# A change to a kernel

A Trainium2 kernel in raw Bass. Each change is traced through the code before it is run; then its result is given, and at the end why.

## The inputs

From the reference program:

~~~python
D_MODEL = 1024
BATCH = 1
SEQ = 128
DEPTH = 2
DEC_BATCH = 1
DEC_SEQ = 128
PAST_LEN = 128
GRID_W = 64
GLA_HEADS = 4
GLA_DK = 64
GLA_DV = 128
GLA_KEY = GLA_HEADS * GLA_DK
GLA_VAL = GLA_HEADS * GLA_DV
GLA_GATE_RANK = 16
GLA_GATE_NORM = 16.0
GLA_CHUNK = 64
CONV_CH = 256
CONV_WIDTH = 31
NA_HEADS = 4
NA_HD = 64
NA_DIM = NA_HEADS * NA_HD
NA_WIN_ROWS = 8
NA_WIN_COLS = 16
NA_QBLOCK = 16
NA_KBLOCK = NA_QBLOCK + NA_WIN_COLS
MIX_WIDTH = GLA_VAL + CONV_CH + NA_DIM
IN_SPLITS = (GLA_KEY, GLA_KEY, GLA_VAL, GLA_VAL, 2 * GLA_GATE_RANK, 2 * CONV_CH, NA_DIM, NA_DIM, NA_DIM)
IN_WIDTH = 2 * GLA_KEY + 2 * GLA_VAL + 2 * GLA_GATE_RANK + 2 * CONV_CH + 3 * NA_DIM
N_EXPERTS = 64
TOP_K = 8
N_GROUPS = 8
TOPK_GROUPS = 4
EXPERT_DIM = 256
SHARED_DIM = 256
ROUTED_SCALE = 2.5
MOE_BLOCK = 128
EPS = 1e-6
kernel_name = 'hybrid_gla_conv_natten_moe_diffusion_step'
~~~

The reference program's inputs, by name, type and shape:

~~~text
x_prompt: float32 [1, 128, 1024]
x_sample: float32 [1, 128, 1024]
state_gla: float32 [1, 2, 2, 4, 64, 128]
cache_na_k: float32 [1, 2, 4, 128, 64]
cache_na_v: float32 [1, 2, 4, 128, 64]
c: float32 [1, 1024]
c_ctx: float32 [1024]
w_ada: float32 [2, 1024, 6144]
b_ada: float32 [2, 6144]
norm_mix: float32 [2, 1024]
norm_ffn: float32 [2, 1024]
w_in: float32 [2, 1024, 2848]
gla_w_gate: float32 [2, 2, 16, 256]
gla_b_gate: float32 [2, 2, 256]
gla_out_norm: float32 [2, 128]
conv_dw: float32 [2, 31, 256]
conv_dw_b: float32 [2, 256]
conv_ln_g: float32 [2, 256]
conv_ln_b: float32 [2, 256]
conv_pw: float32 [2, 256, 256]
na_q_norm: float32 [2, 64]
na_k_norm: float32 [2, 64]
na_rpb: float32 [2, 4, 15, 31]
w_out: float32 [2, 1024, 1024]
router_w: float32 [2, 1024, 64]
router_bias: float32 [2, 64]
exp_w_gate: float32 [2, 64, 1024, 256]
exp_w_up: float32 [2, 64, 1024, 256]
exp_w_down: float32 [2, 64, 256, 1024]
sh_w_gate: float32 [2, 1024, 256]
sh_w_up: float32 [2, 1024, 256]
sh_w_down: float32 [2, 256, 1024]
~~~

## The kernel

This version passes the check below. Parts that the changes do not touch are left out, as marked.

~~~python
import concourse.bass as bass
from concourse import mybir
F32 = mybir.dt.float32
BF16 = mybir.dt.bfloat16
ALU = mybir.AluOpType
ACT = mybir.ActivationFunctionType
AX = mybir.AxisListType
P = 128
D = 1024
KT = D // P
DEPTH = 2
STREAMS = 2
HEADS = 4
DK = 64
DV = 128
PAIRS = HEADS // 2
RANK = 16
CONV_CH = 256
TAPS = 31
HALO = TAPS // 2
GRID_W = 64
WIN_ROWS = 8
WIN_COLS = 16
RPB_COLS = 2 * WIN_COLS - 1
RPB_HEAD = (2 * WIN_ROWS - 1) * RPB_COLS
IN_WIDTH = 2848
EXPERTS = 64
GROUPS = 8
PER_GROUP = EXPERTS // GROUPS
TOP_K = 8
TOP_GROUPS = 4
FF = 256
ROUTED_SCALE = 2.5
EPS = 1e-6
LEVELS = 7
NEVER = -1e30
SLOTS = 4
SLOT = 3 * KT * FF
ADA_CHUNKS = 12
ADA_FIRST = 4
IN_CHUNKS = [(1536, 544), (0, 512), (512, 512), (2080, 768), (1024, 512)]
OUT_CHUNKS = 2
PRE_SLOTS = 3
C_ADA = len(IN_CHUNKS)
C_OUT = C_ADA + ADA_CHUNKS
C_SH = C_OUT + OUT_CHUNKS
PRE = C_SH + 1
ADA_LATER = ADA_CHUNKS - ADA_FIRST
ADA_EARLY = 5
ADA_GLA = 9
UNITS_IN = [(0, 0, 2 * RANK, True, None)] + [(0, 2 * RANK + P * j, P, True, None) for j in range(4)]
UNITS_IN += [(1, P * j, P, True, None) for j in range(4)]
UNITS_IN += [(2, 0, 512, False, st) for st in range(STREAMS)]
UNITS_IN += [(3, c0, w, False, st) for st in range(STREAMS) for c0, w in ((0, 512), (512, 256))]
UNITS_IN += [(4, 0, 512, False, st) for st in range(STREAMS)]
LAST_UNIT = [max(u for u, unit in enumerate(UNITS_IN) if unit[0] == c) for c in range(len(IN_CHUNKS))]
PROJ_BANKS = (2, 3, 6, 7)
STORES = 4
TILE = 32
WIDTHS = [(4,), (1, 1, 1, 1), (2, 2), (3, 1), (2, 2), (1, 1, 1, 1), (3, 1), (2, 2), (2, 2), (1, 1, 1, 1),
          (3, 1), (2, 2), (2, 2), (1, 1, 1, 1), (3, 1), (2, 2), (2, 2), (3, 1), (1, 1, 1, 1), (2, 2), (3, 1),
          (2, 1, 1), (2, 2), (3, 1), (2, 2), (1, 1, 1, 1)]
PASSES = len(WIDTHS)
WIDE = [sum(ws.count(w) for ws in WIDTHS) for w in range(5)]
def placed():
    at = {w: sum(WIDE[w + 1:]) for w in range(1, 5)}
    experts = []
    for ws in WIDTHS:
        first = 0
        experts.append([])
        for w in ws:
            experts[-1].append((at[w], first, w))
            at[w] += 1
            first += w
    return experts
PLACED = placed()
LOADED = [(p, r) for p, experts in enumerate(PLACED) for r, first, w in experts]
EXPERT_PASS = [p for p, r in LOADED]
assert sorted(r for p, r in LOADED) == list(range(EXPERTS)) and all(sum(ws) == P // TILE for ws in WIDTHS)
LEFT_ROUNDS = 2
R_DW, R_DWB, R_LNG, R_LNB, R_ON, R_QN, R_KN, R_END = 0, 31, 32, 33, 34, 35, 36, 37
SIGNALS = """x_loaded c_loaded const_set const_step matrices c_sig c_step first_in0 first_in1
first_in2 first_in3 first_done first_kept first_bias bias_next small_in vec_in norm_in attn_in shared_in chunk_in0 chunk_in1 chunk_in2
gate_in0 gate_in1 gate_in2 gate_in3 down_in0 down_in1 down_in2 down_in3 act_step dve_step ada_done ada_kept bias_in square_done var_ready
root_ready mod_shown h_ready hT_shown hT_ready vec_shown vec_ready proj_done proj_kept z_shown la_log la_ready
conv_sig tap conv_ready convT_shown ctok_ready convB_shown conv_neg cact_ready pw_shown cat_conv nq_ready
kco_ready nT_shown nT_ready bias_ready scores_shown max_ready p_exp p_ready pT_shown pT_ready pv_shown cat_na
gg_sig decay_shown E_ready X_ready pair_shown masked att_ready o_shown go_ready goT_shown cat_gla st_pre
st_exp kd_ready st_shown st_kept mix_shown x_mid logits_shown scored g2_shown g2_kept stored y_out hs1 hs2 hs3 ordered tables_shown
tables_kept sorted_shown order_ready
rest1 rest2 chosen_ready counted places sh_gu sh_silu sh_act sh_turned sh_kept sh_done G_ready
S_ready X_shown X_kept gu_done silu_done act_done turned turn_kept Y_shown Y_kept scattered left_in left_base left_hot left_G left_Xs
left_Xk left_gu left_silu left_act left_turned left_kept left_Ys left_Yk left_done""".split()
def rpb_window(rpb, layer, head, half):
    flat = rpb.rearrange("l h r c -> l (h r c)")
    first = head * RPB_HEAD + (WIN_ROWS - 2 + half) * RPB_COLS + (WIN_COLS - 1) - (GRID_W - 1)
    row = flat[layer, first:first + 1]
    ap = [list(d) for d in row.ap]
    return bass.AP(row.tensor, row.offset, [[1, GRID_W], [RPB_COLS, 2], [1, GRID_W]])
def expert_slot(e):
    return (e + 2) % SLOTS
def build(nc, A):
    def sb(name, shape, dt=F32):
        return nc.alloc_sbuf_tensor(name, shape, dt)
    s = {name: nc.alloc_semaphore(name) for name in SIGNALS}
    ring = sb("ring", [P, SLOTS, SLOT])
    x = sb("x", [P, STREAMS, D])
    ada = sb("ada", [P, ADA_CHUNKS, P])
    h = sb("h", [P, STREAMS, D])
    gbc = sb("gbc", [P, D])
    hT = sb("hT", [P, KT, STREAMS * P])
    mid = sb("mid", [P, 5120])
    qT = mid[:, 0:512].rearrange("p (a n) -> p a n", a=PAIRS)
    kT = mid[:, 512:1024].rearrange("p (a n) -> p a n", a=PAIRS)
    v = mid[:, 1024:2048].rearrange("p (s n) -> p s n", s=STREAMS)
    gg = mid[:, 2048:3072].rearrange("p (s n) -> p s n", s=STREAMS)
    la = mid[:, 3072:4096].rearrange("p (s a n) -> p s a n", s=STREAMS, a=2)
    ci = mid[:, 4096:5120].rearrange("p (a n) -> p a n", a=4)
    lrT = sb("lrT", [33, STREAMS * P])
    nax = sb("nax", [P, STREAMS, 3 * HEADS * DK])
    cat = sb("cat", [P, KT, STREAMS * P])
    sm = sb("sm", [P, 256])
    ident = sb("ident", [P, P])
    flip = sb("flip", [P, P])
    pick = sb("pick", [P, 4, STREAMS, P])
    mf = sb("mf", [P, LEVELS + 1, P])
    mb = sb("mb", [P, LEVELS + 1, P])
    suf = sb("suf", [P, 2, P])
    maskf = sb("maskf", [P, LEVELS + 1, P], BF16)
    maskb = sb("maskb", [P, LEVELS, P], BF16)
    maskr = sb("maskr", [P, P])
    tri8 = sb("tri8", [P, GROUPS, GROUPS])
    zero = sb("zero", [P, P])
    cs = sb("cs", [P, KT, 32])
    craw = sb("craw", [P, 3, 2, KT])
    vec = sb("vec", [R_END, CONV_CH])
    vecT = sb("vecT", [P, 2, R_END])
    wg = sb("wg", [33, 2 * HEADS * DK])
    s0 = sb("s0", [P, 2, HEADS, DV])
    gk = sb("gk", [P, DK])
    wpw = sb("wpw", [P, 2, CONV_CH])
    wr = sb("wr", [P, KT, EXPERTS])
    rbias = sb("rbias", [P, EXPERTS])
    hpad = sb("hpad", [P, 2, STREAMS, P + 2 * HALO])
    gate = sb("gate", [P, STREAMS, EXPERTS])
    ones = sb("ones", [P, P])
    wanted = sb("wanted", [P, LEFT_ROUNDS * P])
    caps = sb("caps", [P, EXPERTS])
    expert_no = sb("expert_no", [P, EXPERTS])
    class Scratch:
        def __init__(self, base):
            self.base, self.at = base, 0
        def take(self, n):
            self.at += n
            return self.base[:, self.at - n:self.at]
# ... lines 156 to 174 left out
    E = h[:, :, :].rearrange("p s (l n) -> p s l n", n=P)
    X = hT[:, :, :].rearrange("p k n -> p (k n)").rearrange("p (b l n) -> p b l n", b=2, n=P)
# ... lines 177 to 188 left out
    Y = hTf[:, 0:D]
    tmf = tm[:].rearrange("p l n -> p (l n)")
    G = [tmf[:, 128 * b:128 * (b + 1)].bitcast(BF16).rearrange("p (s n) -> p s n", s=STREAMS)
         for b in range(2)]
    S = tmf[:, 384:640].rearrange("p (s n) -> p s n", s=STREAMS)
# ... lines 194 to 196 left out
    biased = naf[:, 128:256].rearrange("p (s n) -> p s n", s=2)
    chosen = naf[:, 256:384].rearrange("p (s n) -> p s n", s=2)
    top = naf[:, 384:512].rearrange("p (s g n) -> p s g n", s=2, n=8)
    ties = naf[:, 1092:1220].rearrange("p (s g n) -> p s g n", s=2, n=8)
    beats = naf[:, 1220:1348].rearrange("p (s g n) -> p s g n", s=2, n=8)
    grp = naf[:, 640:656].rearrange("p (s g) -> p s g", s=2)
    place = naf[:, 700:828].rearrange("p (s e) -> p s e", s=2)
    load = naf[0:EXPERTS, 836:900]
    left_i = naf[0:EXPERTS, 900:964].bitcast(mybir.dt.int32)
    any_left = naf[0:EXPERTS, 692:693]
    any_left_i = naf[0:EXPERTS, 693:694].bitcast(mybir.dt.int32)
    own_load = naf[0:EXPERTS, 1092:1156]
    own_key = naf[0:EXPERTS, 1156:1220]
    keys = naf[0:EXPERTS, 1220:1284]
    order = naf[0:EXPERTS, 1284:1348]
    order_i = naf[0:EXPERTS, 1348:1412].bitcast(mybir.dt.int32)
    load_rank = naf[0:EXPERTS, 1412:1413]
    sel = naf[:, 964:1092].rearrange("p (s e) -> p s e", s=2)
    rank, best = (naf[:, at:at + 16].rearrange("p (s n) -> p s n", s=2) for at in (656, 672))
    tot = naf[:, 688:690]
    ps = nc.alloc_psum_tensor("ps", [P, 8, 512], F32)
    def bank(b, lo=0, hi=512):
        return ps[:, b, lo:hi]
    const_steps = [0]
    def step(ins):
        const_steps[0] += 1
        ins.then_inc(s["const_step"], 1)
    def steps_done(eng):
        eng.wait_ge(s["const_step"], const_steps[0])
    def keep(view, cond, fill, base, pattern, mult):
        step(nc.gpsimd.affine_select(out=view, in_=view, compare_op=cond, fill=fill, base=base,
                                     pattern=pattern, channel_multiplier=mult))
    def number(view, pattern, base=0, mult=0):
        step(nc.gpsimd.iota(view, pattern, base=base, channel_multiplier=mult,
                            allow_small_or_imprecise_dtypes=True))
    def halves(lv):
        w = P >> (lv + 1)
        return ([t[:, lv, :].rearrange("p (b a r) -> p b a r", a=2, r=w)[:, :, a, :]
                 for t in (mf, mb, maskf, maskb)] for a in range(2))
    def ada_product(w, out):
        for kt in range(KT):
            for c in range(4):
                last = nc.tensor.matmul(out[32 * c:32 * (c + 1), :], cs[:, kt, :], w[:, kt, P * c:P * (c + 1)],
                                        start=(kt == 0), stop=(kt == KT - 1))
        return last
    def ada_weights(slot):
        return ring[:, slot, 0:KT * 512].rearrange("p (k n) -> p k n", k=KT)
    def ada_columns(which, n):
        return A["w_ada"][which, :, 512 * n:512 * (n + 1)].rearrange("(p k) n -> p k n", k=KT)
    def load_bias(eng, which, lo, hi, sem):
        for c in range(4):
            eng.dma_start(ada[32 * c + 2:32 * c + 3, lo:hi, :],
                          A["b_ada"][bass.ds(which, 1), :].rearrange("l (n c m) -> l n c m", c=4, m=P)[:, lo:hi, c, :])\
               .then_inc(sem, 16)
    CONSTANTS = ((cs, 0.0), (ident, 0.0), (flip, 0.0), (pick, 0.0), (mf, 1.0), (mb, 1.0), (suf, 1.0), (maskf, 1.0),
                 (maskb, 1.0), (maskr, 0.0), (tri8, 1.0), (zero, 0.0), (s0, 0.0), (wg, 0.0), (lrT, 1.0), (hpad, 0.0),
                 (ones, 1.0)) + tuple(
                     (caps[:, sum(WIDE[w + 1:]):sum(WIDE[w:])], float(TILE * w)) for w in range(1, 5))
    first_in = [s["first_in0"], s["first_in1"], s["first_in2"], s["first_in3"]]
    with nc.Block() as block:
        @block.gpsimd
        def _(pool):
            number(wanted[:], [[1, LEFT_ROUNDS * P]])
            number(expert_no[:], [[0, EXPERTS]], mult=1)
            pool.wait_ge(s["const_set"], len(CONSTANTS))
            keep(ident[:], ALU.not_equal, 1.0, 0, [[-1, P]], 1)
            keep(flip[:], ALU.not_equal, 1.0, -(P - 1), [[1, P]], 1)
            for c in range(4):
                for st in range(STREAMS):
                    keep(pick[:, c, st, :], ALU.not_equal, 1.0, -(32 * c + st), [[0, P]], 1)
            keep(mf[:, LEVELS, :], ALU.is_ge, 0.0, 0, [[1, P]], -1)
            keep(mb[:, LEVELS, :], ALU.is_ge, 0.0, 0, [[-1, P]], 1)
            keep(suf[:, 0, :], ALU.is_ge, 0.0, -1, [[-1, P]], 1)
            keep(suf[:, 1, :], ALU.is_ge, 0.0, -1, [[1, P]], -1)
            step(nc.gpsimd.memset(maskf[:, LEVELS, :], 0.0))
            rows = [maskr[64 * half:64 * half + 64, :].rearrange("p (r k) -> p r k", k=GRID_W) for half in range(2)]
            for half in range(2):
                steps_done(pool)
                keep(rows[half][:, :, 0:48], ALU.is_ge, NEVER, -(GRID_W - 1 - 8), [[0, 2], [1, 48]], 1)
            steps_done(pool)
            keep(tri8[:], ALU.is_ge, 0.0, -1, [[1, GROUPS], [-1, GROUPS]], 0)
            steps_done(pool)
            for c in range(4):
                for st in range(STREAMS):
                    keep(pick[:, c, st, :], ALU.not_equal, 1.0, -(32 * c + 2), [[0, P]], 1)
            keep(maskf[:, LEVELS, :], ALU.not_equal, 2.0, 0, [[-1, P]], 1)
            for half in range(2):
                steps_done(pool)
                keep(rows[half][:, :, 16:64], ALU.is_ge, NEVER, GRID_W - 1 + 7 - 16, [[0, 2], [-1, 48]], -1)
            steps_done(pool)
        @block.sync
        def _(sp):
            sp.dma_start(craw[:, 0, 0, :], A["c_ctx"].rearrange("(p k) -> p k", k=KT)).then_inc(s["c_loaded"], 16)
            sp.dma_start(craw[:, 0, 1, :], A["c"][0].rearrange("(p k) -> p k", k=KT)).then_inc(s["c_loaded"], 16)
            for n in range(ADA_FIRST):
                sp.dma_start(ada_weights(n), ada_columns(0, n)).then_inc(first_in[n], 16)
            for st, name in ((0, "x_prompt"), (1, "x_sample")):
                sp.dma_start(x[:, st, :], A[name][0]).then_inc(s["x_loaded"], 16)
            sp.wait_ge(s["x_loaded"], 32)
        @block.tensor
        def _(pe):
            pe.wait_ge(s["c_step"], 1)
            for n in range(ADA_FIRST):
                pe.wait_ge(first_in[n], 16)
                ada_product(ada_weights(n), ps[:, n, 0:P]).then_inc(s["first_done"], 1)
        @block.scalar
        def _(act):
            act.wait_ge(s["c_loaded"], 32)
            nc.scalar.activation(craw[:, 1], craw[:, 0], ACT.Sigmoid).then_inc(s["c_sig"], 1)
            for n in range(ADA_FIRST):
                act.wait_ge(s["first_done"], n + 1)
                nc.scalar.copy(ada[:, n, :], ps[:, n, 0:P]).then_inc(s["first_kept"], 1)
            act.wait_ge(s["first_kept"], ADA_FIRST)
            load_bias(act, 0, 0, ADA_FIRST, s["first_bias"])
            act.wait_ge(s["first_bias"], 64)
        @block.vector
        def _(dve):
            for t, val in CONSTANTS:
                nc.vector.memset(t[:], val).then_inc(s["const_set"], 1)
            dve.wait_ge(s["c_sig"], 1)
            dve.wait_ge(s["const_set"], 1)
            nc.vector.tensor_tensor(cs[:, :, 0:2].rearrange("p k s -> p s k"), craw[:, 0], craw[:, 1],
                                    ALU.mult).then_inc(s["c_step"], 1)
    def dma_in(eng, out, in_, sem):
        eng.dma_start(out, in_).then_inc(sem, 16)
    def pre_slot(n):
        return n % PRE_SLOTS
    def pre_loaded(eng, n):
        eng.wait_ge(chunk_in[pre_slot(n)], 16 * (n // PRE_SLOTS + 1))
    def load_gate_up(eng, slot, weights, sem):
        for j, w in enumerate(weights):
            dma_in(eng, slot[:, KT * FF * j:KT * FF * (j + 1)].rearrange("p (k n) -> p k n", k=KT),
                   w.rearrange("(p k) n -> p k n", k=KT), sem)
    def load_down(eng, slot, w, sem):
        dma_in(eng, slot[:, 2 * KT * FF:SLOT].rearrange("p (j n) -> p j n", j=2),
               w.rearrange("(p j) n -> p j n", j=2), sem)
    def gate_up(slot, k):
        return slot[:, 0:2 * KT * FF].rearrange("p (a k n) -> p a k n", a=2, k=KT)[:, :, k, :]
    def down(slot, j, half):
        return slot[:, 2 * KT * FF:SLOT].rearrange("p (j n) -> p j n", j=2)[:, j, 512 * half:512 * (half + 1)]
    def chunk_used(eng, n):
        if n < C_ADA:
            eng.wait_ge(s["proj_done"], LAST_UNIT[n] + 1)
        elif n < C_OUT:
            eng.wait_ge(s["ada_done"], n - C_ADA + 1)
        elif n < C_SH:
            eng.wait_ge(s["mix_shown"], 2 * (n - C_OUT + 1))
        else:
            eng.wait_ge(s["sh_done"], STREAMS)
# ... lines 346 to 348 left out
    N_SMALL, N_VEC, N_ATTN = 18, 8, 2 * HEADS + 2
# ... lines 350 to 352 left out
    with nc.Block() as block:
# ... lines 354 to 411 left out
            def gate_up_free(k):
                slot = expert_slot(k)
                if k >= SLOTS:
                    sp.wait_ge(s["gu_done"], EXPERT_PASS[k - SLOTS] + 1)
                elif slot < PRE_SLOTS:
                    chunk_used(sp, max(n for n in range(PRE) if pre_slot(n) == slot))
                else:
                    sp.wait_ge(s["st_kept"], 1)
                    sp.wait_ge(s["go_ready"], STREAMS)
                    sp.wait_ge(s["stored"], 16 * STORES * (layer + 1))
# ... lines 422 to 436 left out
        def rsqrt_dve(dve, link, k, ss, v, r0, t, r, scale):
            nc.vector.tensor_scalar(v, ss, scale, EPS, ALU.mult, ALU.add).then_inc(s["var_ready"], 1)
            dve.wait_ge(s["root_ready"], k + 1)
            link(nc.vector.tensor_tensor(t, r0, r0, ALU.mult))
            link(nc.vector.tensor_tensor(t, t, v, ALU.mult))
            link(nc.vector.tensor_scalar(t, t, -0.5, 1.5, ALU.mult, ALU.add))
            link(nc.vector.tensor_tensor(r, r0, t, ALU.mult))
        def rsqrt_act(act, link, k, v, r0):
            act.wait_ge(s["var_ready"], k + 1)
            link(nc.scalar.activation(r0, v, ACT.Ln))
            nc.scalar.activation(r0, r0, ACT.Exp, scale=-0.5).then_inc(s["root_ready"], 1)
        def numbers(k, part):
            at, n = ((0, 2), (20, 16), (10, 2), (100, 4), (120, 4), (140, 2))[k]
            return sm[:, at + n * part:at + n * (part + 1)]
        N_IN, N_QK, N_CONV, N_GLA, N_FFN = 0, 1, 2, 3, 5
# ... lines 452 to 470 left out
        def ada_bank(m):
            return bank(m % 2 if m < ADA_EARLY else 4 + m % 2 if m < ADA_GLA else 5, 0, P)
        @block.tensor
        def _(pe):
            mm = nc.tensor.matmul
            def show(n, st, b):
                for c in range(4):
                    last = mm(bank(b, P * c, P * (c + 1)), pick[:, c, st, :], ada[:, n, :], start=True, stop=True)
                return last
            def modulation(k):
                for st in range(STREAMS):
                    for half in range(2):
                        show(6 * k + 2 + half, st, 4 * st + half)
                    for half in range(2):
                        last = show(6 * k + half, st, 4 * st + 2 + half)
                    last.then_inc(s["mod_shown"], 1)
            def turn_h(k):
                for st in range(STREAMS):
                    pe.wait_ge(s["h_ready"], STREAMS * k + st + 1)
                    ht = h[:, st, :].rearrange("t (p k) -> t k p", k=KT)
                    for kt in range(KT):
                        last = nc.tensor.transpose(bank(4 * st + kt // 4, P * (kt % 4), P * (kt % 4 + 1)),
                                                   ht[:, kt, :], ident[:])
                    last.then_inc(s["hT_shown"], 1)
            def ada_step(m):
                pre_loaded(pe, C_ADA + m)
                if m == 0:
                    pe.wait_ge(s["la_ready"], STREAMS)
                elif m == ADA_EARLY + 1:
                    pe.wait_ge(s["cat_conv"], 1)
                elif m > ADA_GLA:
                    pe.wait_ge(s["ada_kept"], m)
                elif m != ADA_EARLY and m > 1:
                    pe.wait_ge(s["ada_kept"], m - 1)
                ada_product(ada_weights(pre_slot(C_ADA + m)), ada_bank(m)).then_inc(s["ada_done"], 1)
# ... lines 506 to 609 left out
            def decays(g):
                st, a, dr = g // 4, g // 2 % 2, g % 2
                if g:
                    pe.wait_ge(s["E_ready"], g)
                m = (mf, mb)[dr]
                for b in range(2):
                    last = mm(bank(b), la[:, st, dr, P * a:P * (a + 1)],
                              m[:, 4 * b:4 * (b + 1), :].rearrange("p l n -> p (l n)"), start=True, stop=True)
                last.then_inc(s["decay_shown"], 1)
# ... lines 619 to 672 left out
            def mix(half, st, tiles):
                w = ada_weights(pre_slot(C_OUT + half))
                for kt in tiles:
                    last = mm(bank(PROJ_BANKS[2 * half + st]), cat[:, kt, P * st:P * (st + 1)], w[:, kt, :],
                              start=(kt == HEADS), stop=(kt == HEADS - 1))
                return last
# ... lines 679 to 744 left out
            def gather(X_bank, onehot, half):
                for k in range(KT // 2):
                    for st in range(STREAMS):
                        for part in range(3):
                            last = mm(bank(X_bank, P * k, P * (k + 1)), hs[:, part, st, KT // 2 * half + k, :],
                                      onehot[:, st],
                                      start=(st == 0 and part == 0), stop=(st == STREAMS - 1 and part == 2))
                return last
            def tiles(p):
                k0 = EXPERT_PASS.index(p)
                return [(TILE * (first + i), expert_slot(k0 + c))
                        for c, (r, first, w) in enumerate(PLACED[p]) for i in range(w)]
            def gate_up_pass(b, tiles):
                for kt in range(KT):
                    for first, slot in tiles:
                        last = mm(ps[first:first + TILE, 4, :], X_e[:, b, kt, first:first + TILE],
                                  gate_up(ring[:, slot, :], kt), start=(kt == 0), stop=(kt == KT - 1))
                return last
            def turn_weights():
                for st in range(STREAMS):
                    nc.tensor.transpose(bank(5, FF + P * st, FF + P * (st + 1)),
                                        S[:, st], ident[:])
            def turn_acts():
                a_in = acts[:, 0, :].rearrange("t (p j) -> t j p", j=2)
                for j in range(2):
                    last = nc.tensor.transpose(bank(5, P * j, P * (j + 1)), a_in[:, j, :], ident[:])
                return last
            def down_pass(tiles, half):
                for j in range(2):
                    for first, slot in tiles:
                        last = mm(ps[first:first + TILE, 7, :], turn[:, P * j + first:P * j + first + TILE],
                                  down(ring[:, slot, :], j, half), start=(j == 0), stop=(j == 1))
                return last
            def scatter():
                for st in range(STREAMS):
                    for half in range(2):
                        last = mm(bank(2 * st + half), turn[:, FF + P * st:FF + P * (st + 1)],
                                  Y[:, 512 * half:512 * (half + 1)], start=False, stop=False, skip_group_check=True)
                return last
# ... lines 784 to 799 left out
                                  start=False, stop=False, skip_group_check=True)
                last.then_inc(s["sh_done"], 1)
            for p in range(PASSES):
                q = p % 2
                used = [EXPERT_PASS.index(p) + c for c in range(len(PLACED[p]))]
                for k in used:
                    pe.wait_ge(gate_in[expert_slot(k)], 32 * (k // SLOTS + 1))
                pe.wait_ge(s["X_kept"], 2 * p + 2)
                gate_up_pass(q, tiles(p)).then_inc(s["gu_done"], 1)
                if p:
                    pe.wait_ge(s["Y_kept"], 2 * p)
                    scatter().then_inc(s["scattered"], 1)
                pe.wait_ge(s["S_ready"], p + 1)
                turn_weights()
                pe.wait_ge(s["act_done"], p + 1)
                turn_acts().then_inc(s["turned"], 1)
                if p + 1 < PASSES:
                    pe.wait_ge(s["G_ready"], p + 2)
                    gather(6, G[1 - q], 0).then_inc(s["X_shown"], 1)
                for k in used:
                    pe.wait_ge(down_in[expert_slot(k)], 16 * (k // SLOTS + 1))
                pe.wait_ge(s["turn_kept"], p + 1)
                down_pass(tiles(p), 0).then_inc(s["Y_shown"], 1)
                if p + 1 < PASSES:
                    pe.wait_ge(s["X_kept"], 2 * p + 3)
                    gather(6, G[1 - q], 1).then_inc(s["X_shown"], 1)
                pe.wait_ge(s["Y_kept"], 2 * p + 1)
                down_pass(tiles(p), 1).then_inc(s["Y_shown"], 1)
            pe.wait_ge(s["Y_kept"], 2 * PASSES)
            scatter().then_inc(s["scattered"], 1)
            left_any = pe.value_load(any_left_i[0:1, 0:1], min_val=0, max_val=STREAMS * P)
            with pe.If(left_any > 0):
                pe.wait_ge(s["scattered"], PASSES)
                pe.sem_inc(s["left_done"], 1)
                left_tiles = [(TILE * i, 0) for i in range(P // TILE)]
                with pe.Fori(0, EXPERTS) as k:
                    tokens = pe.value_load(left_i[0:1, bass.ds(k, 1)], min_val=0, max_val=STREAMS * P)
                    for r in range(LEFT_ROUNDS):
                        m = k * LEFT_ROUNDS + r + 1
                        with pe.If(tokens > P * r):
                            pe.wait_ge(s["left_G"], m)
                            gather(6, G[0], 0).then_inc(s["left_Xs"], 1)
                            turn_weights()
                            pe.wait_ge(s["left_Xk"], m * 2 - 1)
                            gather(6, G[0], 1).then_inc(s["left_Xs"], 1)
                            pe.wait_ge(s["left_Xk"], m * 2)
                            pe.wait_ge(s["left_in"], k * 48 + 48)
                            gate_up_pass(0, left_tiles).then_inc(s["left_gu"], 1)
                            pe.wait_ge(s["left_act"], m)
                            turn_acts().then_inc(s["left_turned"], 1)
                            pe.wait_ge(s["left_kept"], m)
                            down_pass(left_tiles, 0).then_inc(s["left_Ys"], 1)
                            pe.wait_ge(s["left_Yk"], m * 2 - 1)
                            down_pass(left_tiles, 1).then_inc(s["left_Ys"], 1)
                            pe.wait_ge(s["left_Yk"], m * 2)
                            scatter().then_inc(s["left_done"], 1)
                            pe.wait_ge(s["left_done"], m + 1)
                        with pe.Else():
                            for name, n in (("left_Xs", 2), ("left_gu", 1), ("left_turned", 1), ("left_Ys", 2),
                                            ("left_done", 1)):
                                pe.sem_inc(s[name], n)
        @block.scalar
        def _(act):
            count = [0]
            def link(ins):
                count[0] += 1
                ins.then_inc(s["act_step"], 1)
                act.wait_ge(s["act_step"], count[0])
            def two(b):
                return ps[:, b:b + 2, :].rearrange("p b n -> p (b n)")
            def squares(k):
                for st in range(STREAMS):
                    if k == N_FFN:
                        act.wait_ge(s["x_mid"], 3 + st)
                    last = nc.scalar.activation(h[:, st, :], x[:, st, :], ACT.Square,
                                                accum_out=numbers(k, 0)[:, st:st + 1])
                last.then_inc(s["square_done"], 1)
            def keep_hT(k):
                for st in range(STREAMS):
                    act.wait_ge(s["hT_shown"], STREAMS * k + st + 1)
                    nc.scalar.copy(hT[:, :, P * st:P * (st + 1)], two(4 * st).rearrange("p (k n) -> p k n", n=P))\
                      .then_inc(s["hT_ready"], 1)
            squares(0)
            rsqrt_act(act, link, N_IN, numbers(N_IN, 1), numbers(N_IN, 2))
            def keep_ada(m):
                act.wait_ge(s["ada_done"], m + 1)
                nc.scalar.copy(ada[:, (ADA_FIRST + m) % ADA_CHUNKS, :], ada_bank(m)).then_inc(s["ada_kept"], 1)
            keep_hT(0)
            for u, (c, c0, w, by_channel, st) in enumerate(UNITS_IN):
                act.wait_ge(s["proj_done"], u + 1)
                b = PROJ_BANKS[u % len(PROJ_BANKS)]
                wide = bank(b, 0, STREAMS * P)
                if u == 0:
                    last = nc.scalar.copy(lrT[0:2 * RANK, :], ps[0:2 * RANK, b, 0:STREAMS * P])
                elif c == 0:
                    last = nc.scalar.copy(ci[:, u - 1, :], wide)
                elif c == 1 and u < 7:
                    last = nc.scalar.mul(qT[:, u - 5, :], wide, float(DK) ** -0.5)
                elif c == 1:
                    last = nc.scalar.copy(kT[:, u - 7, :], wide)
                else:
                    last = nc.scalar.copy(((v, nax, gg)[c - 2])[:, st, c0:c0 + w], bank(b, 0, w))
                last.then_inc(s["proj_kept"], 1)
                if u == LAST_UNIT[3]:
                    rsqrt_act(act, link, N_QK, numbers(N_QK, 1), numbers(N_QK, 2))
                if u == 3:
                    act.wait_ge(s["vec_shown"], 1)
                    nc.scalar.copy(vecT[:], bank(5, 0, 2 * 64).rearrange("p (c r) -> p c r", c=2)[:, :, 0:R_END])\
                      .then_inc(s["vec_ready"], 1)
                if u == 4:
                    for st2 in range(STREAMS):
                        act.wait_ge(s["z_shown"], st2 + 1)
                        z = la[:, st2, :, :].rearrange("p a n -> p (a n)")
                        link(nc.scalar.activation(z, bank(st2), ACT.Abs))
                        link(nc.scalar.activation(z, z, ACT.Exp, scale=-1.0))
# ... lines 915 to 996 left out
                last = nc.scalar.copy(g2[:, st, :], two(4 * st))
            last.then_inc(s["g2_kept"], 1)
            for part, left, done in ((1, "rest1", "hs2"), (2, "rest2", "hs3")):
                for st in range(STREAMS):
                    act.wait_ge(s[left], st + 1)
                    nc.scalar.copy(hs[:, part, st], h[:, st, :].rearrange("t (n k) -> t k n", k=KT))\
                      .then_inc(s[done], 1)
            for st in range(STREAMS):
                if st == 1:
                    act.wait_ge(s["tables_shown"], 1)
                    nc.scalar.copy(tables, ps[0:EXPERTS, 6, :].rearrange("p (a n) -> p a n", a=4))\
                      .then_inc(s["tables_kept"], 1)
                act.wait_ge(s["sh_gu"], st + 1)
                nc.scalar.activation(silu[:, st, :], bank(4 + st, 0, FF), ACT.Silu).then_inc(s["sh_silu"], 1)
            def keep_X(b, half):
                return nc.scalar.copy(X_e[:, b, KT // 2 * half:KT // 2 * (half + 1), :],
                                      bank(6).rearrange("p (k n) -> p k n", n=P))
            act.wait_ge(s["X_shown"], 1)
            keep_X(0, 0).then_inc(s["X_kept"], 1)
            for st in range(STREAMS):
                act.wait_ge(s["sh_turned"], st + 1)
                nc.scalar.copy(sh_actT[:, st, :], bank(4 + st, 0, FF)).then_inc(s["sh_kept"], 1)
            act.wait_ge(s["X_shown"], 2)
            keep_X(0, 1).then_inc(s["X_kept"], 1)
            act.wait_ge(s["sh_done"], STREAMS)
            act.wait_ge(s["places"], 1)
            for p in range(PASSES):
                act.wait_ge(s["gu_done"], p + 1)
                act.wait_ge(s["sh_act"], STREAMS)
                nc.scalar.activation(silu[:, 0, :], bank(4, 0, FF), ACT.Silu).then_inc(s["silu_done"], 1)
                act.wait_ge(s["turned"], p + 1)
                nc.scalar.copy(turn, bank(5)).then_inc(s["turn_kept"], 1)
                if p + 1 < PASSES:
                    for half in range(2):
                        act.wait_ge(s["X_shown"], 2 * p + 3 + half)
                        keep_X(1 - p % 2, half).then_inc(s["X_kept"], 1)
            left_any = act.value_load(any_left_i[0:1, 0:1], min_val=0, max_val=STREAMS * P)
            with act.If(left_any > 0):
                with act.Fori(0, EXPERTS) as k:
                    tokens = act.value_load(left_i[0:1, bass.ds(k, 1)], min_val=0, max_val=STREAMS * P)
                    for r in range(LEFT_ROUNDS):
                        m = k * LEFT_ROUNDS + r + 1
                        with act.If(tokens > P * r):
                            act.wait_ge(s["left_done"], m)
                            if r == 0:
                                e = act.value_load(order_i[0:1, bass.ds(k, 1)], min_val=0, max_val=EXPERTS - 1)
                                load_gate_up(act, ring[:, 0, :],
                                             [A[w][layer, bass.ds(e, 1)][0] for w in ("exp_w_gate", "exp_w_up")],
                                             s["left_in"])
                                load_down(act, ring[:, 0, :], A["exp_w_down"][layer, bass.ds(e, 1)][0], s["left_in"])
                            for half in range(2):
                                act.wait_ge(s["left_Xs"], m * 2 - 1 + half)
                                keep_X(0, half).then_inc(s["left_Xk"], 1)
                            act.wait_ge(s["left_gu"], m)
                            nc.scalar.activation(silu[:, 0, :], bank(4, 0, FF), ACT.Silu).then_inc(s["left_silu"], 1)
                            act.wait_ge(s["left_turned"], m)
                            nc.scalar.copy(turn, bank(5)).then_inc(s["left_kept"], 1)
                        with act.Else():
                            for name, n in (("left_Xk", 2), ("left_silu", 1), ("left_kept", 1)):
                                act.sem_inc(s[name], n)
                            if r == 0:
                                act.sem_inc(s["left_in"], 48)
        @block.vector
        def _(dve):
            count = [0]
            def link(ins):
                count[0] += 1
                ins.then_inc(s["dve_step"], 1)
                dve.wait_ge(s["dve_step"], count[0])
            tt, ts, stt = nc.vector.tensor_tensor, nc.vector.tensor_scalar, nc.vector.scalar_tensor_tensor
            def two(b):
                return ps[:, b:b + 2, :].rearrange("p b n -> p (b n)")
            tmflat = tm[:].rearrange("p l n -> p (l n)")
            def modulate(k, norm):
                dve.wait_ge(s["square_done"], k + 1)
                rsqrt_dve(dve, link, norm, *[numbers(norm, j) for j in range(5)], 1.0 / D)
                dve.wait_ge(s["norm_in"], 16 * (k + 1))
                for st in range(STREAMS):
                    dve.wait_ge(s["mod_shown"], STREAMS * k + st + 1)
                    link(stt(out=tmflat, in0=two(4 * st), scalar=1.0, in1=gbc[:], op0=ALU.add, op1=ALU.mult))
                    link(stt(out=h[:, st, :], in0=x[:, st, :], scalar=numbers(norm, 4)[:, st:st + 1], in1=tmflat,
                             op0=ALU.mult, op1=ALU.mult))
                    tt(h[:, st, :], h[:, st, :], two(4 * st + 2), ALU.add).then_inc(s["h_ready"], 1)
            modulate(0, N_IN)
            for st in range(STREAMS):
                dve.wait_ge(s["la_log"], st + 1)
                z = la[:, st, :, :].rearrange("p a n -> p (a n)")
                link(stt(out=z, in0=bank(st), scalar=0.0, in1=z, op0=ALU.min, op1=ALU.subtract))
                ts(z, z, 1.0 / 16.0, None, ALU.mult).then_inc(s["la_ready"], 1)
            dve.wait_ge(s["conv_sig"], 1)
            for c in range(2):
                link(tt(hpad[:, c, :, HALO:HALO + P], ci[:, c, :].rearrange("p (s t) -> p s t", s=2),
                        csig[:, c, :].rearrange("p (s t) -> p s t", s=2), ALU.mult))
            dve.wait_ge(s["vec_ready"], 1)
            for t in range(TAPS):
                for c in range(2):
                    k = 2 * t + c
                    shifted = hpad[:, c, :, t:t + P]
                    wt = vecT[:, c, R_DW + t:R_DW + t + 1]
                    if t == 0:
                        ins = ts(cacc[:, c, :, :], shifted, wt, vecT[:, c, R_DWB:R_DWB + 1], ALU.mult, ALU.add)
                    else:
                        dve.wait_ge(s["tap"], k - 1)
                        ins = stt(out=cacc[:, c, :, :], in0=shifted, scalar=wt, in1=cacc[:, c, :, :],
                                  op0=ALU.mult, op1=ALU.add)
                    ins.then_inc(s["tap"], 1)
            dve.wait_ge(s["tap"], 2 * TAPS)
            nc.vector.memset(sm[:, 176:177], 0.0).then_inc(s["conv_ready"], 1)
            dve.wait_ge(s["proj_kept"], LAST_UNIT[3] + 1)
            dve.wait_ge(s["hT_ready"], STREAMS)
            link(tt(sq, nax[:, :, 0:512], nax[:, :, 0:512], ALU.mult))
            link(nc.vector.tensor_reduce(numbers(N_QK, 0), sq.rearrange("p s (g d) -> p (s g) d", d=DK), AX.X, ALU.add))
            rsqrt_dve(dve, link, N_QK, *[numbers(N_QK, j) for j in range(5)], 1.0 / DK)
            r = numbers(N_QK, 4)
            link(ts(r.rearrange("p (s g) -> p s g", s=2)[:, :, 0:HEADS], r.rearrange("p (s g) -> p s g", s=2)[:, :, 0:HEADS],
                    float(DK) ** -0.5, None, ALU.mult))
            for st in range(STREAMS):
                last = tt(nq[:, st, :].rearrange("p (g d) -> p g d", d=DK),
# ... lines 1115 to 1238 left out
            link(nc.vector.tensor_copy(own_load, ps[0:EXPERTS, 2, 192:192 + EXPERTS]))
            link(stt(out=own_key, in0=own_load, scalar=-float(EXPERTS), in1=expert_no[0:EXPERTS, :], op0=ALU.mult,
                     op1=ALU.add))
            link(ts(keys, ps[0:EXPERTS, 2, 128:128 + EXPERTS], -float(EXPERTS), None, ALU.mult))
            link(tt(keys, keys, wanted[0:EXPERTS, 0:EXPERTS], ALU.add))
            link(tt(keys, own_key, keys, ALU.is_gt))
# ... lines 1245 to 1248 left out
            link(nc.vector.tensor_copy(load, ps[0:EXPERTS, 7, 320:320 + EXPERTS]))
            link(tt(load, load, caps[0:EXPERTS, :], ALU.subtract))
            link(ts(load, load, 0.0, None, ALU.max))
            nc.vector.tensor_copy(left_i, load)
# ... lines 1253 to 1257 left out
            def runs(p):
                out = []
                for r, first, w in PLACED[p]:
                    if out and out[-1][0] + out[-1][3] == r and out[-1][2] == w:
                        out[-1][3] += 1
                    else:
                        out.append([r, first, w, 1])
                return [(r, TILE * first, TILE * w, n) for r, first, w, n in out]
            def spread(t, r, cap, n):
                return t[:, :, r:r + n].unsqueeze(3).broadcast_to([P, STREAMS, n, cap])
            def onehot(out, p):
                for r, first, cap, n in runs(p):
                    last = tt(out[:, :, first:first + n * cap].rearrange("p s (n c) -> p s n c", n=n),
                              wanted[:, 0:cap].unsqueeze(1).unsqueeze(1).broadcast_to([P, STREAMS, n, cap]),
                              spread(place, r, cap, n), ALU.is_equal)
                return last
            def weigh(hot, p):
                for r, first, cap, n in runs(p):
                    last = tt(S[:, :, first:first + n * cap].rearrange("p s (n c) -> p s n c", n=n),
                              hot[:, :, first:first + n * cap].rearrange("p s (n c) -> p s n c", n=n),
                              spread(gate, r, cap, n), ALU.mult)
                return last
            dve.wait_ge(s["places"], 1)
            onehot(G[0], 0).then_inc(s["G_ready"], 1)
            onehot(G[1], 1).then_inc(s["G_ready"], 1)
            dve.wait_ge(s["G_ready"], 1)
            weigh(G[0], 0).then_inc(s["S_ready"], 1)
            for st in range(STREAMS):
                dve.wait_ge(s["sh_silu"], st + 1)
                tt(acts[:, st, :], silu[:, st, :], bank(4 + st, FF, 2 * FF), ALU.mult).then_inc(s["sh_act"], 1)
            dve.wait_ge(s["sh_turned"], STREAMS)
            for p in range(PASSES):
                dve.wait_ge(s["silu_done"], p + 1)
                tt(acts[:, 0, :], silu[:, 0, :], bank(4, FF, 2 * FF), ALU.mult).then_inc(s["act_done"], 1)
                dve.wait_ge(s["Y_shown"], 2 * p + 1)
                nc.vector.tensor_copy(Y[:, 0:512], bank(7)).then_inc(s["Y_kept"], 1)
                if p + 1 < PASSES:
                    dve.wait_ge(s["G_ready"], p + 2)
                    weigh(G[(p + 1) % 2], p + 1).then_inc(s["S_ready"], 1)
                if p + 2 < PASSES:
                    dve.wait_ge(s["S_ready"], p + 1)
                    onehot(G[p % 2], p + 2).then_inc(s["G_ready"], 1)
                dve.wait_ge(s["Y_shown"], 2 * p + 2)
                nc.vector.tensor_copy(Y[:, 512:1024], bank(7)).then_inc(s["Y_kept"], 1)
            left_any = dve.value_load(any_left_i[0:1, 0:1], min_val=0, max_val=STREAMS * P)
            with dve.If(left_any > 0):
                tt(place, place, caps[:].unsqueeze(1).broadcast_to([P, STREAMS, EXPERTS]), ALU.subtract)\
                  .then_inc(s["left_base"], 1)
                dve.wait_ge(s["left_base"], 1)
                with dve.Fori(0, EXPERTS) as k:
                    tokens = dve.value_load(left_i[0:1, bass.ds(k, 1)], min_val=0, max_val=STREAMS * P)
                    for r in range(LEFT_ROUNDS):
                        m = k * LEFT_ROUNDS + r + 1
                        with dve.If(tokens > P * r):
                            dve.wait_ge(s["left_done"], m)
                            tt(G[0], wanted[:, P * r:P * (r + 1)].unsqueeze(1).broadcast_to([P, STREAMS, P]),
                               place[:, :, bass.ds(k, 1)].broadcast_to([P, STREAMS, P]), ALU.is_equal)\
                              .then_inc(s["left_hot"], 1)
                            dve.wait_ge(s["left_hot"], m)
                            tt(S, G[0], gate[:, :, bass.ds(k, 1)].broadcast_to([P, STREAMS, P]), ALU.mult)\
                              .then_inc(s["left_G"], 1)
                            dve.wait_ge(s["left_silu"], m)
                            tt(acts[:, 0, :], silu[:, 0, :], bank(4, FF, 2 * FF), ALU.mult).then_inc(s["left_act"], 1)
                            for half in range(2):
                                dve.wait_ge(s["left_Ys"], m * 2 - 1 + half)
                                nc.vector.tensor_copy(Y[:, 512 * half:512 * (half + 1)], bank(7))\
                                  .then_inc(s["left_Yk"], 1)
                        with dve.Else():
                            for name, n in (("left_hot", 1), ("left_G", 1), ("left_act", 1), ("left_Yk", 2)):
                                dve.sem_inc(s[name], n)
                dve.wait_ge(s["left_done"], LEFT_ROUNDS * EXPERTS + 1)
            dve.wait_ge(s["scattered"], PASSES)
            for st in range(STREAMS):
                link(tt(tmflat, two(2 * st), g2[:, st, :], ALU.mult))
                link(tt(x[:, st, :], x[:, st, :], tmflat, ALU.add))
        @block.gpsimd
        def _(pool):
            with pool.If(layer < 1):
                for lv in range(LEVELS):
                    w = P >> (lv + 1)
                    nb = P // (2 * w)
                    early, late = halves(lv)
                    blocks = [[-2 * w, nb], [0, w]]
                    keep(late[0], ALU.is_ge, 0.0, -w, blocks, 1)
                    keep(early[0], ALU.is_ge, 0.0, -1, [[-2 * w, nb], [-1, w]], 1)
                    keep(early[1], ALU.is_ge, 0.0, 0, [[-2 * w, nb], [-1, w]], 1)
                    keep(late[1], ALU.is_ge, 0.0, -w, blocks, 1)
                    keep(late[2], ALU.is_ge, 0.0, 0, blocks, 1)
                    step(nc.gpsimd.memset(early[2], 0.0))
                    keep(early[3], ALU.is_ge, 0.0, -w, blocks, 1)
                    step(nc.gpsimd.memset(late[3], 0.0))
                steps_done(pool)
                for lv in range(LEVELS):
                    w = P >> (lv + 1)
                    nb = P // (2 * w)
                    early, late = halves(lv)
                    blocks_up = [[2 * w, nb], [0, w]]
                    tok_up = [[2 * w, nb], [1, w]]
                    keep(late[0], ALU.is_ge, 0.0, w, tok_up, -1)
                    keep(early[0], ALU.is_ge, 0.0, w - 1, blocks_up, -1)
                    keep(early[1], ALU.is_ge, 0.0, w - 1, blocks_up, -1)
                    keep(late[1], ALU.is_ge, 0.0, w - 1, tok_up, -1)
                    keep(late[2], ALU.is_ge, 0.0, w - 1, blocks_up, -1)
                    keep(early[3], ALU.is_ge, 0.0, 2 * w - 1, blocks_up, -1)
                steps_done(pool)
                pool.sem_inc(s["matrices"], 1)
            with pool.Else():
                pool.sem_inc(s["matrices"], 1)
            pool.wait_ge(s["attn_in"], 16 * N_ATTN)
            nc.gpsimd.tensor_tensor(biasr, biasr, maskr[:].unsqueeze(1).broadcast_to([P, HEADS, P]), ALU.add)\
              .then_inc(s["bias_ready"], 1)
            pool.wait_ge(s["small_in"], 16 * N_SMALL)
            pool.wait_ge(s["nq_ready"], 1)
            nc.gpsimd.tensor_tensor(kco.rearrange("p (h d) -> p h d", h=HEADS),
                                    nq[:, 0, 256:512].rearrange("p (h d) -> p h d", h=HEADS),
                                    gk[:].unsqueeze(1).broadcast_to([P, HEADS, DK]), ALU.mult).then_inc(s["kco_ready"], 1)
            pool.wait_ge(s["kco_ready"], 1)
            dma_in(pool, A["new_cache_na_k"][0, layer].rearrange("h t d -> t h d"),
                   kco.rearrange("p (h d) -> p h d", h=HEADS), s["stored"])
            dma_in(pool, A["new_cache_na_v"][0, layer].rearrange("h t d -> t h d"),
                   nax[:, 0, 512:768].rearrange("p (h d) -> p h d", h=HEADS), s["stored"])
            pool.wait_ge(s["pv_shown"], 1)
            pool.wait_ge(s["X_ready"], 1)
            for g in range(1, 8):
                decayed(pool, nc.gpsimd.tensor_tensor, g)
# ... lines 1383 to 1396 left out
        def _(pool):
            for name in SIGNALS:
                if name not in ("stored", "const_step", "x_loaded", "c_sig", "c_step", "y_out", "c_loaded", "const_set",
                                "first_in0", "first_in1", "first_in2", "first_in3", "first_done", "first_kept",
                                "first_bias"):
                    pool.sem_clear(s[name])
# ... lines 1403 to 1405 left out
        def _(sp):
            sp.dma_start(A["y_prompt"][0], x[:, 0, :]).then_inc(s["y_out"], 16)
            sp.dma_start(A["y_sample"][0], x[:, 1, :]).then_inc(s["y_out"], 16)
            sp.wait_ge(s["y_out"], 32)
_INS = ["x_prompt", "x_sample", "state_gla", "cache_na_k", "cache_na_v", "c", "c_ctx", "w_ada", "b_ada", "norm_mix",
# ... lines 1411 to 1413 left out
_OUTS = [("y_prompt", (1, 128, 1024)), ("y_sample", (1, 128, 1024)), ("new_state_gla", (1, 2, 2, 4, 64, 128)),
         ("new_cache_na_k", (1, 2, 4, 128, 64)), ("new_cache_na_v", (1, 2, 4, 128, 64))]
def kernel(**inputs):
# ... lines 1417 to 1421 left out
    for name in _INS:
        a = _np.ascontiguousarray(inputs[name])
        arrays[f"in_{name}"] = a
        tensors[name] = nc.dram_tensor(f"in_{name}", a.shape, F32, kind="ExternalInput").ap()
    for name, shape in _OUTS:
        tensors[name] = nc.dram_tensor(f"out_{name}", shape, F32, kind="ExternalOutput").ap()
# ... lines 1428 to 1431 left out
~~~

## The check

Each version is built for the chip and then run in the instruction-level simulator with its race detector on. The run must end, and the outputs must be finite and agree with the reference within bounds. A version can fail by a data race, a semaphore race, a deadlock, NaN or inf, wrong values, a read of memory that it has not written, or a refusal by the build. The simulator fills memory that was never written with NaN and refuses most reads of bytes that still belong to an earlier tile.

## Change 1, to the kernel above

~~~diff
--- before.py
+++ after.py
@@ -57,9 +57,7 @@
 PROJ_BANKS = (2, 3, 6, 7)
 STORES = 4
 TILE = 32
-WIDTHS = [(4,), (1, 1, 1, 1), (2, 2), (3, 1), (2, 2), (1, 1, 1, 1), (3, 1), (2, 2), (2, 2), (1, 1, 1, 1),
-          (3, 1), (2, 2), (2, 2), (1, 1, 1, 1), (3, 1), (2, 2), (2, 2), (3, 1), (1, 1, 1, 1), (2, 2), (3, 1),
-          (2, 1, 1), (2, 2), (3, 1), (2, 2), (1, 1, 1, 1)]
+WIDTHS = [(3, 1), (2, 2), (1, 1, 1, 1)] * 8
 PASSES = len(WIDTHS)
 WIDE = [sum(ws.count(w) for ws in WIDTHS) for w in range(5)]
 def placed():
@@ -90,7 +88,7 @@
 tables_kept sorted_shown order_ready
 rest1 rest2 chosen_ready counted places sh_gu sh_silu sh_act sh_turned sh_kept sh_done G_ready
 S_ready X_shown X_kept gu_done silu_done act_done turned turn_kept Y_shown Y_kept scattered left_in left_base left_hot left_G left_Xs
-left_Xk left_gu left_silu left_act left_turned left_kept left_Ys left_Yk left_done""".split()
+left_Xk left_gu left_silu left_act left_turned left_kept left_Ys left_Yk left_done left_over""".split()
 def rpb_window(rpb, layer, head, half):
     flat = rpb.rearrange("l h r c -> l (h r c)")
     first = head * RPB_HEAD + (WIN_ROWS - 2 + half) * RPB_COLS + (WIN_COLS - 1) - (GRID_W - 1)
@@ -251,7 +249,7 @@
     CONSTANTS = ((cs, 0.0), (ident, 0.0), (flip, 0.0), (pick, 0.0), (mf, 1.0), (mb, 1.0), (suf, 1.0), (maskf, 1.0),
                  (maskb, 1.0), (maskr, 0.0), (tri8, 1.0), (zero, 0.0), (s0, 0.0), (wg, 0.0), (lrT, 1.0), (hpad, 0.0),
                  (ones, 1.0)) + tuple(
-                     (caps[:, sum(WIDE[w + 1:]):sum(WIDE[w:])], float(TILE * w)) for w in range(1, 5))
+                     (caps[:, sum(WIDE[w + 1:]):sum(WIDE[w:])], float(TILE * w)) for w in range(1, 5) if WIDE[w])
     first_in = [s["first_in0"], s["first_in1"], s["first_in2"], s["first_in3"]]
     with nc.Block() as block:
         @block.gpsimd
@@ -854,6 +852,7 @@
                             pe.wait_ge(s["left_Yk"], m * 2)
                             scatter().then_inc(s["left_done"], 1)
                             pe.wait_ge(s["left_done"], m + 1)
+                            pe.sem_inc(s["left_over"], 1)
                         with pe.Else():
                             for name, n in (("left_Xs", 2), ("left_gu", 1), ("left_turned", 1), ("left_Ys", 2),
                                             ("left_done", 1)):
@@ -1051,6 +1050,8 @@
                             nc.scalar.activation(silu[:, 0, :], bank(4, 0, FF), ACT.Silu).then_inc(s["left_silu"], 1)
                             act.wait_ge(s["left_turned"], m)
                             nc.scalar.copy(turn, bank(5)).then_inc(s["left_kept"], 1)
+                            act.wait_ge(s["left_done"], m + 1)
+                            act.sem_inc(s["left_over"], 1)
                         with act.Else():
                             for name, n in (("left_Xk", 2), ("left_silu", 1), ("left_kept", 1)):
                                 act.sem_inc(s[name], n)
@@ -1322,6 +1323,8 @@
                                 dve.wait_ge(s["left_Ys"], m * 2 - 1 + half)
                                 nc.vector.tensor_copy(Y[:, 512 * half:512 * (half + 1)], bank(7))\
                                   .then_inc(s["left_Yk"], 1)
+                            dve.wait_ge(s["left_done"], m + 1)
+                            dve.sem_inc(s["left_over"], 1)
                         with dve.Else():
                             for name, n in (("left_hot", 1), ("left_G", 1), ("left_act", 1), ("left_Yk", 2)):
                                 dve.sem_inc(s[name], n)
~~~

### Trace

1. The hunks in order.
- `WIDTHS` becomes `[(3, 1), (2, 2), (1, 1, 1, 1)] * 8`; this moves `PASSES`, `WIDE`, `PLACED`, `EXPERT_PASS`, `caps`, ring slots and the overflow `left_i`.
- `SIGNALS` gains `left_over`: one more semaphore, cleared by the Pool loop.
- `CONSTANTS` skips a `caps` memset where `WIDE[w]` is 0; the count on `const_set` changes.
- TensorE, If branch of the overflow loop: `pe.sem_inc(s["left_over"], 1)` after the wait on `left_done`.
- ScalarE, If branch: waits `left_done >= m + 1`, then increments `left_over`.
- VectorE, If branch: the same two lines.

2. Table arithmetic. `PASSES` = 24. Experts per triple: 2 + 2 + 4 = 8, times 8 = 64. Each row sums to 4 = `P // TILE`. `WIDE` = [0, 40, 16, 8, 0]. Start ranks: w=4 at 0, w=3 at 0, w=2 at 8, w=1 at 24. Ranks 0..7, 8..23, 24..63 cover 0..63 once, so the assert holds.

3. `caps`. Slices: w=1 gives 24:64 = 32.0, w=2 gives 8:24 = 64.0, w=3 gives 0:8 = 96.0; w=4 would be 0:0 and is dropped by `if WIDE[w]`. All 64 columns are written. `CONSTANTS` has 17 + 3 = 20 entries; Pool waits `len(CONSTANTS)`, and the VectorE loop increments once per entry: 20 against 20.

4. Ring slots. Pass 0 uses k = 0, 1 (slots 2, 3); pass 1 uses k = 2, 3 (slots 0, 1); pass 2 uses k = 4..7 (slots 2, 3, 0, 1); pass 23 uses k = 60..63. Does `gate_up_free` wait on the pass that needs the load? k = 4 waits `gu_done >= EXPERT_PASS[0] + 1` = 1; k = 7 waits `EXPERT_PASS[3] + 1` = 2; k = 8 (pass 3) waits 3; k = 63 waits `EXPERT_PASS[59] + 1` = 23, met by pass 22. No pass has more than 4 experts, so k − 4 always lies in an earlier pass. In pass 0 the second expert, k = 1, now takes slot 3, guarded by the `else` arm on `st_kept`, `go_ready`, `stored`. The lines that issue the loads (422 to 436) are left out.

5. `runs` and tiles. Pass 0: `[(0,0,3),(24,3,1)]` gives columns 0:96 and 96:128. Pass 1: ranks 8, 9 merge, cap 64, n = 2. Pass 2: ranks 25..28 merge, cap 32, n = 4. Pass 23: ranks 60..63. All 128 columns of `G` and `S` are written each pass. Matmul outputs start at partitions 0, 32, 64, 96, the tile positions that the Trainium skill page "TensorE: Matmul & The Clock Gate" allows. `start=(kt == 0)` clears only the quadrant each tile writes.

6. How much overflow is there now? The old table had `WIDE` = [0, 32, 24, 7, 1], total capacity 26 × 128 = 3328. The new total is 24 × 128 = 3072, for 256 × 8 = 2048 assignments, mean 32 per expert. Old: rank 0 had 128, ranks 1..7 had 96, ranks 8..31 had 64. New: rank 0 drops to 96 and ranks 24..31 drop from 64 to 32. An expert at rank 24 of 64 by load sits near or above the mean of 32. So `load - caps > 0` is likely for some rank in 24..31 or rank 0, and `left_any > 0` is likely true. The irregular old table looks fitted to avoid this path, so its lines need their own trace.

7. `left_over`. No printed line waits on it, and the diff adds no wait. It is incremented by three engines and cleared by Pool in the following block. One more semaphore on a list of about 135 fits the 256 on the core (the Trainium skill page "Trainium Architecture — The Big Picture"), of which some are reserved. The increments follow a wait and gate nothing; their order against the clear rests on the block end, lines 1383 to 1396, left out.

8. `left_done` values. TensorE sets 1 on entry after `scattered >= PASSES`. Round m raises it to m + 1, by `scatter().then_inc` or by the Else `sem_inc`. The end value is 129 = `LEFT_ROUNDS * EXPERTS + 1`. Can the new waits `left_done >= m + 1` block? Scatter m needs `left_Yk >= 2m` and `left_kept >= m`; both increments are issued before the new waits on their engines. No cycle forms.

9. Could Else increments meet a wait early? Take k = 24 taken at r = 0 (m = 49), r = 1 skipped (m = 50). The Trainium skill page "PSUM — Partial Sum Buffer" warns that a sequencer instruction waits only for dispatch of earlier instructions, not completion. Before the change VectorE's Else for m = 50 could raise `left_Yk` while the copy of half 1 was in flight, meeting TensorE's wait for 98 falsely. Now VectorE holds at `left_done >= 50`, which needs scatter 49, which needs `left_Yk >= 98` from the real copy. The same holds for ScalarE: `left_kept`, `left_Xk`, `left_silu` and `left_in` (24 × 48 + 48 = 1200) are all consumed by TensorE before scatter 49. TensorE had its own wait already. In skipped rounds before m = 49, each semaphore has a single producing engine and reaches only the count for m − 1. The added waits close this hazard.

10. Data hazards in a taken round. `G[0]` and `S` are rewritten after `left_done >= m`, which follows the last readers on TensorE. Ring slot 0 is reloaded after the same wait on ScalarE; for the first taken round that implies all 24 scatters. Bank 6: the second gather waits `left_Xk >= 2m − 1`. Bank 5: `turn_weights` and `turn_acts` write, ScalarE copies after `left_turned`; matmuls complete in program order on TensorE. Bank 4: Silu, then VectorE after `left_silu`. Bank 7: half 1 waits `left_Yk >= 2m − 1`. `gather` reads `G[0]` after `left_G`, itself behind `left_hot`. Each pair has its wait.

11. `place -= caps` runs at If entry before any `left_done` wait. Its earlier reader is `onehot(G[1], 23)` at p = 21; VectorE waits `G_ready >= 24` at p = 22, which orders it. `left_i` is written at line 1252 without a `then_inc` and read by `value_load` on three engines; the ordering lies in lines 1253 to 1257, left out. `any_left_i` likewise.

12. Values. After the subtraction, token slot `place - cap` in 0..255 matches `wanted[:, P*r:P*(r+1)]`; two rounds cover up to 256 − 32 = 224 leftovers. Tokens within cap go negative and match nothing. Weights come from `order_i[k]`, the gate from column k, both by rank. Unmatched rows have `S` = 0 and finite `Y`. `scatter` accumulates with `start=False` into banks 0..3, read after `left_done >= 129`.

13. Weighing. The new table is consistent, and no printed line shows a certain fault. The risk lies in the overflow path, now probably live: first a semaphore race from Else increments or from unwatched `left_over` increments against the clear, next a race on `left_i`. The riskiest new access is scatter reading `Y` on a `left_Yk` count that an Else increment could fill; `dve.wait_ge(s["left_done"], m + 1)` closes it. A pass is expected, with moderate confidence.

Verdict before the run: it passes the check (chance of passing: 62 in 100).

### Result

The version passed the check.

## Why change 1 passed

A near version failed with a semaphore race:

~~~text
SemaphoreRace: PE (I-5962) waits for semaphore $238 left_kept >= 1, which can be met by Activation (I-6679) (incremented it to 1) and also by Activation (I-6708) (incremented it to 2): on hardware the wait may pass after either.
~~~

From that version to this one:

~~~diff
--- before.py
+++ after.py
@@ -89,5 +89,5 @@
 rest1 rest2 chosen_ready counted places sh_gu sh_silu sh_act sh_turned sh_kept sh_done G_ready
 S_ready X_shown X_kept gu_done silu_done act_done turned turn_kept Y_shown Y_kept scattered left_in left_base left_hot left_G left_Xs
-left_Xk left_gu left_silu left_act left_turned left_kept left_Ys left_Yk left_done""".split()
+left_Xk left_gu left_silu left_act left_turned left_kept left_Ys left_Yk left_done left_over""".split()
 def rpb_window(rpb, layer, head, half):
     flat = rpb.rearrange("l h r c -> l (h r c)")
@@ -853,4 +853,5 @@
                             scatter().then_inc(s["left_done"], 1)
                             pe.wait_ge(s["left_done"], m + 1)
+                            pe.sem_inc(s["left_over"], 1)
                         with pe.Else():
                             for name, n in (("left_Xs", 2), ("left_gu", 1), ("left_turned", 1), ("left_Ys", 2),
@@ -1050,4 +1051,6 @@
                             act.wait_ge(s["left_turned"], m)
                             nc.scalar.copy(turn, bank(5)).then_inc(s["left_kept"], 1)
+                            act.wait_ge(s["left_done"], m + 1)
+                            act.sem_inc(s["left_over"], 1)
                         with act.Else():
                             for name, n in (("left_Xk", 2), ("left_silu", 1), ("left_kept", 1)):
@@ -1321,4 +1324,6 @@
                                 nc.vector.tensor_copy(Y[:, 512 * half:512 * (half + 1)], bank(7))\
                                   .then_inc(s["left_Yk"], 1)
+                            dve.wait_ge(s["left_done"], m + 1)
+                            dve.sem_inc(s["left_over"], 1)
                         with dve.Else():
                             for name, n in (("left_hot", 1), ("left_G", 1), ("left_act", 1), ("left_Yk", 2)):
~~~

The exposed place is the overflow loop, where a skipped round counts with sequencer increments: `act.sem_inc(s[name], n)` in the Else arm raises `left_kept`, the semaphore that `nc.scalar.copy(turn, bank(5)).then_inc(s["left_kept"], 1)` raises on completion. The message names `left_kept >= 1`, so m = 1 (k = 0, r = 0) ran: rank 0, whose cap fell from 128 to 96. I-6679, which raised it to 1, is then the copy. I-6708, which raised it to 2, is the Else increment of r = 1: a second copy would stand behind `act.wait_ge(s["left_done"], m)` with m = 2, which follows the wait that the message names.

The rule comes from the Trainium skill page "PSUM — Partial Sum Buffer": a sequencer instruction waits for dispatch of earlier instructions, not completion. The Else increment could therefore meet `pe.wait_ge(s["left_kept"], m)` while `turn` is still being written, and `down_pass` would read it stale. Message and page agree.

`act.wait_ge(s["left_done"], m + 1)` closes it. `left_done` reaches 2 only through `scatter()`, which TensorE issues after its wait on `left_kept >= 1`, so only the copy can meet that wait. `dve.wait_ge(s["left_done"], m + 1)` does the same for `left_Yk` (that race not run separately). No printed line waits on `left_over`; whether its increments matter is not run. The older kernel has the same Else lines; its larger caps likely kept `left_any` at 0. Chip behaviour: not run.

The trace in hindsight. Step 9 decided it: Else increments against in-flight completions, closed by the added `left_done` waits. Its example, m = 49, was a guess; the message shows m = 1, rank 0, which step 6 gave as an alternative.

False: step 6, the old `WIDE`. Counted from the removed lines it is [0, 33, 23, 7, 1], so ranks 8..30 had 64 and only ranks 24..30 drop from 64 to 32; the total of 3328 is right. False in part: step 9, where TensorE is said to consume `left_silu`; VectorE waits on it, and TensorE follows through `left_act`, so the conclusion holds. Loose: step 7, "a list of about 135"; `SIGNALS` held 142 names and now holds 143, which still fits.

Steps 4, 7 and 11 rested on left-out lines; step 6 guessed the loads. The pass settles, for the simulator, the slot 3 load in pass 0, the `left_over` clear and the ordering of `left_i`; the message confirms the overflow path is live under these widths.

To carry over. When a change of capacities makes a runtime If/Else path live, and the Else arm raises with `sem_inc` a semaphore that the If arm raises with `then_inc`, check that each engine waits at the end of its If arm on something that follows the consumer's wait, or that follows the If arm's own increments of that semaphore, or, where those increments are all on compute instructions, that it has an explicit drain there. A sequencer increment does not wait for earlier engine instructions to complete.
